# A change to a kernel

A Trainium2 kernel in raw Bass. Each change is traced through the code before it is run; then its result is given, and at the end why.

## The inputs

From the reference program:

~~~python
D_MODEL = 1024
BATCH = 1
SEQ = 256
DEPTH = 2
MIX_WIDTH = D_MODEL
M_HEADS = 4
M_HEAD_DIM = (MIX_WIDTH // 2) // M_HEADS
M_WIDTH = M_HEADS * M_HEAD_DIM
A_HEADS = 8
A_HEAD_DIM = (MIX_WIDTH - M_WIDTH) // A_HEADS
A_WIDTH = A_HEADS * A_HEAD_DIM
D_FF = 4 * D_MODEL
CONV_WIDTH = 5
M_CHUNK = 64
DILATED_PATTERNS = ((128, 1), (512, 4), (2048, 16))
BAND_BLOCK = 64
ROPE_THETA = 10000.0
NORM_EPS = 1e-6
NEG_INF = -1e30
IN_SPLITS = (M_WIDTH, M_WIDTH, M_WIDTH, M_WIDTH, 2 * M_HEADS, 2 * M_HEADS, A_WIDTH, A_WIDTH, A_WIDTH)
IN_WIDTH = 4 * M_WIDTH + 4 * M_HEADS + 3 * A_WIDTH
N_MIXERS = 2
POOL_WINDOWS = (2, 4, 8, 16)
POOL_GROUPS = len(POOL_WINDOWS)
POOL_GROUP_DIM = D_MODEL // POOL_GROUPS
N_HEADS = 16
N_KV_GROUPS = 4
HEADS_PER_GROUP = N_HEADS // N_KV_GROUPS
HEAD_DIM = D_MODEL // N_HEADS
Q_DIM = N_HEADS * HEAD_DIM
KV_DIM = N_KV_GROUPS * HEAD_DIM
N_BRANCHES = 3
IN_PROJ_DIM = Q_DIM + 2 * N_BRANCHES * KV_DIM + N_BRANCHES * N_HEADS
CMP_STRIDE = 16
def setup_inputs(seed=0):
    out = dict(first_inputs(seed))
    for name, value in second_inputs(seed + 1).items():
        if name != "x":
            out[name + "_2"] = value
    return out
def setup_inputs(seed=0):
    import zlib
    import numpy as np
    out = dict(_drawn_inputs(seed))
    spreads = {}
    factors = {'gate_i_b': 8.0,
     'head_norm_g': 3.848,
     'nsa_pe_k_2': 8.0,
     'nsa_w1_k_2': 3.085,
     'nsa_w2_k_2': 3.171,
     'nsa_pe_v_2': 3.909}
    for name, (base, spread) in spreads.items():
        noise = np.random.default_rng([zlib.crc32(name.encode()), seed]).standard_normal(out[name].shape)
        drawn = base * np.exp(spread * noise) if base else spread * noise
        out[name] = __import__('jax').numpy.asarray(drawn.astype(out[name].dtype))
    for name, factor in factors.items():
        out[name] = (out[name] * factor).astype(out[name].dtype)
    return out
~~~

## The kernel

This version passes the check below. Parts that the changes do not touch are left out, as marked.

~~~python
import math
from contextlib import ExitStack
import numpy as np
import concourse.bass as bass
from concourse import mybir
F32 = mybir.dt.float32
F32R = mybir.dt.float32r
I32 = mybir.dt.int32
ALU = mybir.AluOpType
ACT = mybir.ActivationFunctionType
AX = mybir.AxisListType
P = 128
S = 256
D = 1024
KB = D // P
# ... lines 16 to 21 left out
FE = 3584
# ... lines 23 to 26 left out
    def add(name, a):
        nonlocal n
        a = np.asarray(a, np.float32).reshape(P, -1)
        at[name] = (n, a.shape[1])
        parts.append(a)
        n += a.shape[1]
# ... lines 33 to 67 left out
class Op:
    def __init__(self, eng, fn, waits, part):
        self.eng, self.fn, self.waits, self.part = eng, fn, waits, part
        self.used = self.own = False
        self.extra = 0
        self.unit = None
        self.sem = self.value = None
class Mark:
    def __init__(self, sem, value):
        self.sem, self.value = sem, value
class End:
    def __init__(self, part, eng):
        self.part, self.eng = part, eng
        self.sem = self.value = None
def flat(w):
    return [v for u in w for v in flat(u)] if isinstance(w, (list, tuple)) else [w]
class Queues:
    def __init__(self, nc, sems):
        self.nc, self.sems = nc, sems
        self.parts = ["first"]
        self.part = "first"
        self.q = {}
        self.last = {}
        self.dcount = {}
        self.ends = []
    def enter(self, part):
        self.part = part
        self.parts.append(part)
        self.last = {}
    def end(self, name, eng):
        m = End(name, eng)
        self.ends.append(m)
        return m
    def add(self, eng, fn, waits, chain, own=None):
        ws = []
        for w in waits:
            ws += flat(w)
        ws = [w for w in ws if w is not None]
        prev = self.last.get(eng)
        if chain and prev is not None:
            ws.append(prev)
        for w in ws:
            if isinstance(w, Op):
                w.used = True
        op = Op(eng, fn, ws, self.part)
        if own is not None:
            op.sem, op.value, op.own = own[0], own[1], True
        self.q.setdefault((self.part, eng), []).append(op)
        if chain:
            self.last[eng] = op
        return op
    def pe(self, fn, *w, own=None):
        return self.add("tensor", fn, w, False, own)
    def v(self, fn, *w):
# ... lines 122 to 127 stand in the diff
        return Mark(sem, n)
    def number(self):
        count = {}
        after = {}
        for part in self.parts:
            side = part[1] if isinstance(part, tuple) else None
# ... lines 134 to 157 stand in the diff
            count = ends
            for m in self.ends:
                if m.part == (part[0] if side is not None else part):
                    m.sem, m.value = self.sems[m.eng], count.get(m.eng, 0)
    def emit(self, e, eng, part, seen):
        for op in self.q.get((part, eng), []):
            if op.unit is not None and op.unit >= self.n_units:
                continue
            need = {}
            for w in op.waits:
                if seen.get(w.sem, 0) < w.value:
                    need[w.sem] = max(need.get(w.sem, 0), w.value)
            for sem, value in need.items():
                e.wait_ge(sem, value)
                seen[sem] = value
            ins = op.fn(e)
            if ins is not None and (op.used or op.own):
                ins.then_inc(op.sem, 1 + op.extra)
class Banks:
# ... lines 177 to 183 left out
    def give(self, b, *ops):
        self.free[b] = list(ops)
def build(nc, d, out, tables):
    at, cons_cols, pool_cols = tables
    with ExitStack() as ctx:
        def sem(name):
# ... lines 190 to 196 stand in the diff
        LO = sb("LO", NHL * UNIT, F32R)
        cons = sb("cons", cons_cols)
        par = sb("par", 240)
        bcs = sb("bcs", 2 * D)
        X = sb("X", 2 * D)[:].rearrange("p (t n) -> p t n", t=2)
        XTH = sb("XTH", KB * S, F32R)[:].rearrange("p (k s) -> p k s", k=KB)
        XTL = sb("XTL", KB * S, F32R)[:].rearrange("p (k s) -> p k s", k=KB)
# ... lines 204 to 206 left out
        EPS = sb("EPS", 2)
        TMP2 = sb("TMP2", 512)
        AR = sb("AR", 16416)
        flag = sb("flag", N_EXP, I32)
        s_ring = [sem(f"s_ring{i}") for i in range(NSLOT)]
        s_bc = [sem(f"s_bc{i}") for i in range(2)]
        s_x2, s_id = sem("s_x2"), sem("s_id")
        s_x, s_c, s_p, s_out = sem("s_x"), sem("s_c"), sem("s_p"), sem("s_out")
        s_hi, s_lo, s_use = sem("s_hi"), sem("s_lo"), sem("s_use")
# ... lines 216 to 222 left out
        def sm(n):
            a = small[0]
            if a + n > 512:
                a = 0
            small[0] = a + n
            return SML[:, a:a + n]
# ... lines 229 to 231 left out
        held = []
        late = []
        def split(u):
            def sizes():
                src, k, n = units[u]
                return k * n
            def hi(e):
                if u >= len(units):
                    return None
                n = sizes()
                r, h = (u % NSLOT) * UNIT, (u % NHL) * UNIT
                return e.activation(HI[:, h:h + n], ring[:, r:r + n], ACT.Copy)
            def lo(e):
                if u >= len(units):
                    return None
                n = sizes()
                r, h = (u % NSLOT) * UNIT, (u % NHL) * UNIT
                return e.tensor_tensor(LO[:, h:h + n], ring[:, r:r + n],
                                       HI[:, h:h + n].bitcast(F32), ALU.subtract)
            loaded = Mark(s_ring[u % NSLOT], 16 * (u // NSLOT + 1))
            used = Mark(s_use, u - NHL + 1)
            q.add("scalar", hi, (loaded, used), False, own=(s_hi, u + 1)).unit = u
            q.add("vector", lo, (Mark(s_hi, u + 1),), False, own=(s_lo, u + 1)).unit = u
# ... lines 255 to 262 stand in the diff
                units.append((src, k, n))
            if u == 0:
                for v in range(AHEAD):
                    split(v)
            held.append(u + AHEAD)
            if not defer:
                flush()
            h = (u % NHL) * UNIT
            view = lambda t: t[:, h:h + k * n].rearrange("p (k n) -> p k n", k=k)
            return view(HI), view(LO), Mark(s_lo, u + 1), (s_use, u + 1)
# ... lines 273 to 282 left out
        def of(ready, t):
            return ready[t] if isinstance(ready, dict) else ready
        def gemm_cols(w, a, b, nt, ready, swap=0, major=False, mid=None, banks=None):
            n = b - a
            kk = 4 if n > 256 else 8
# ... lines 288 to 290 left out
            def part(k0, t):
                hv, lv, mk, own = us[k0 // kk]
                _, bank, fr = banks[t]
                ts = slice((t ^ swap) * P, (t ^ swap) * P + P)
                return q.pe(group3(bank[:, 0:n], [
                    (XTH[:, k0 + k, ts], XTL[:, k0 + k, ts], hv[:, k, :], lv[:, k, :])
                    for k in range(kk)], k0 == 0, k0 + kk == KB),
# ... lines 298 to 304 stand in the diff
                    get(k0)
                for t in range(nt):
                    for k0 in range(0, KB, kk):
# ... lines 308 to 313 stand in the diff
                    for t in range(nt):
                        ops[t] = part(k0, t)
                    for f in (mid or {}).get(k0 // kk, ()):
                        f()
            return [(bk[0], bk[1][:, 0:n], ops[t]) for t, bk in enumerate(banks)]
        def gemm_rows(w, a, kb, hb, nt, acc, start, stop, ready, major=False):
            us, ops = [], {}
            def part(k0, t):
                hv, lv, mk, own = us[k0 // 2]
                ts = slice(t * P, t * P + P)
                for nh in range(2):
                    bk = acc[t * 2 + nh]
                    ns = slice(nh * 512, nh * 512 + 512)
                    first = start and k0 == 0
                    ops[t * 2 + nh] = q.pe(group3(psum[:, bk, :], [
                        (HTH[:, hb, k0 + k, ts], HTL[:, hb, k0 + k, ts], hv[:, k, ns],
                         lv[:, k, ns]) for k in range(2)], first, stop and k0 + 2 == kb),
                        ready, mk, acc_free[bk] if first else None,
                        own=own if (t, nh) == (nt - 1, 1) else None)
            def get(k0):
                us.append(unit(w[a + k0 * P:a + (k0 + 2) * P, :].rearrange("(k p) n -> p k n", p=P),
                               2, D, major and k0 + 2 == kb))
            if major:
# ... lines 337 to 346 left out
            return [ops[i] for i in sorted(ops)]
        bc_n = [0]
        bc_free = [None] * 2
        def bcast(src, n):
            i = bc_n[0] % 2
            bc_n[0] += 1
            dst = bcs[:, i * D:i * D + n]
# ... lines 354 to 379 left out
        BA = [4, 5, 6, 7]
# ... lines 381 to 388 left out
        def bc3(ap, n, axis=2):
            a = ap.unsqueeze(axis)
            sh = list(a.shape)
            sh[axis] = n
            return a.to_broadcast(sh)
        def to_cols(src, dst, nblk, ready):
            for tt in range(2):
                for k0 in range(0, nblk, 4):
# ... lines 397 to 402 left out
                    pv = bank.rearrange("p (k s) -> p k s", k=4)
# ... lines 404 to 407 left out
        def split_tile(src, tt, ready):
            op = None
            for k0 in range(0, KB, 4):
# ... lines 411 to 416 left out
                pv = bank.rearrange("p (k s) -> p k s", k=4)
# ... lines 418 to 424 left out
        def split_both(rows, ready):
            done = {}
            def tile(t):
                done[t] = split_tile(lambda k: rows[:, t, k * P:(k + 1) * P], t, ready[t])
            tile(0)
            late.append(lambda: tile(1))
            return done
        ROWS = AR[:, 0:2048].rearrange("p (t n) -> p t n", t=2)
        def norm(kind, g, b, source, cols=True, loaded=None):
# ... lines 434 to 436 left out
            stat, ops = {}, {}
            dst = ROWS if kind == "rms" and cols else X
# ... lines 439 to 449 left out
            def apply(t):
                st, o = stat[t]
                x, r, mv = X[:, t, :], sm(1), sm(2)
                if kind == "ln":
                    o = q.v(lambda e: e.bn_aggr(mv, st), o)
                    o = q.a(lambda e: e.activation(r, mv[:, 1:2], ACT.Sqrt, bias=EPS[:, 0:1]), o)
                    q.v(lambda e: e.scalar_tensor_tensor(x, x, mv[:, 0:1], gv, ALU.subtract,
                                                         ALU.mult), mg)
                    q.v(lambda e: e.reciprocal(r, r), o)
                    ops[t] = q.v(lambda e: e.scalar_tensor_tensor(x, x, r, bv, ALU.mult, ALU.add),
                                 mb)
                else:
                    o = q.v(lambda e: e.tensor_tensor(mv[:, 0:1], st[:, 0:1], st[:, 1:2], ALU.add), o)
                    o = q.a(lambda e: e.activation(r, mv[:, 0:1], ACT.Sqrt, scale=1.0 / D,
                                                   bias=EPS[:, 1:2]), o)
                    q.v(lambda e: e.reciprocal(r, r), o)
                    ops[t] = q.v(lambda e: e.scalar_tensor_tensor(
                        dst[:, t, :], x, r, gv, ALU.mult, ALU.mult), mg)
            def turn(t):
                if cols:
                    done[t] = split_tile(lambda k: dst[:, t, k * P:(k + 1) * P], t, ops[t])
# ... lines 471 to 473 left out
            flush()
            gather(1)
            turn(0)
            apply(1)
            late.append(lambda: turn(1))
            bdone(gi, ops[1])
            if kind == "ln":
# ... lines 481 to 496 stand in the diff
            for nh in range(2):
                for tt, r in enumerate(gemm_cols(w, nh * 512, nh * 512 + 512, 2, yt_ready,
                                                 major=True, banks=[BA[nh], BA[2 + nh]])):
                    out[(tt, nh)] = r
            def source(tt, nh):
                k, bank, o = out[(tt, nh)]
                xs = X[:, tt, nh * 512:nh * 512 + 512]
                op = q.v(lambda e: e.scalar_tensor_tensor(
                    xs, xs, alpha, bank, ALU.mult, ALU.add), o)
# ... lines 506 to 509 left out
        def network(nt, chunks, wu, second, wd, acc, ready, swap=0, mid=None):
# ... lines 511 to 513 left out
            def up(c):
# ... lines 515 to 517 left out
                for tt, (k, bank, o) in enumerate(
                        gemm_cols(wu, a, a + n, nt, ready, swap, nt == 2 and c == 0)):
# ... lines 520 to 523 left out
                    parts.append(op)
                    if not second:
                        op = q.v(lambda e, g=g: e.tensor_tensor(g, g, g, ALU.mult), op)
                        hh[(c, tt)] = op
                if second:
                    for tt, (k, bank, o) in enumerate(
                            gemm_cols(wu, second + a, second + a + n, nt, ready, swap)):
# ... lines 531 to 535 left out
            def turn(c):
                a, n = chunks[c]
                hb = c % 2
                nb = n // P
                for tt in range(nt):
# ... lines 541 to 547 left out
                    pv = bank[:, 0:n].rearrange("p (j s) -> p j s", j=nb)
# ... lines 549 to 581 left out
        def softmax_block(bank, nk, nh, mask, cnt, scale, W, fr_b, o):
            pv = bank.rearrange("p (h k) -> p h k", h=nh)
            w3 = W.rearrange("p (h k) -> p h k", h=nh)
            mx, l = sm(nh), sm(nh)
            rd = q.v(lambda e: e.scalar_tensor_tensor(w3, pv, scale, bc3(mask, nh, 1),
# ... lines 587 to 594 left out
        def transposed_block(blocks, PT, o, fr_pt):
            b, bank, fr = B4.take()
            nb = len(blocks)
# ... lines 598 to 605 left out
        def attention(nblk, qT, kz, v, mask, causal, W4, PT2, obanks, ready, heads, mid=None):
# ... lines 607 to 610 left out
            def weigh(n):
                qt, b = todo[n]
                nk = P if (causal and qt == 0) else S
                L = res[qt][0]
                k, bank, fr = B4.take()
                o = mms(k, bank[:, 0:2 * nk], [(qT[:, b, qt * P:(qt + 1) * P],
                                                kz(b)[:, :, 0:nk])], ready, fr)
                W = W4[:, n % 4, 0:2 * nk]
                w3 = W.rearrange("p (h k) -> p h k", h=2)
                nm = sm(2)
                rd = q.v(lambda e: e.scalar_tensor_tensor(
                    w3, bank[:, 0:2 * nk].rearrange("p (h k) -> p h k", h=2), 0.125,
                    bc3(mask[:, qt, 0:nk], 2, 1), ALU.mult, ALU.add), o, wfree[n % 4])
                B4.give(k, rd)
                o = q.v(lambda e: e.tensor_reduce(nm, w3, AX.X, ALU.max, negate=True))
                for h in range(2):
                    o2 = q.a(lambda e, h=h: e.activation(
                        w3[:, h, :], w3[:, h, :], ACT.Exp, bias=nm[:, h:h + 1],
                        accum_out=L[:, 2 * b + h:2 * b + h + 1]), o)
                probs[n] = W, nk // P, o2
# ... lines 631 to 636 left out
            def gather(n):
                qt, b = todo[n]
                kt = probs[n][1]
                for h in range(2):
# ... lines 641 to 644 left out
                    last = mms(ob, psum[:, ob, col:col + 64],
# ... lines 646 to 660 left out
        def hybrid(l, source):
# ... lines 662 to 664 left out
            A = lambda a, n: AR[:, a:a + n]
# ... lines 666 to 668 left out
            kz = A(2080, 2048).rearrange("p (b h s) -> p b h s", b=4, h=2)
            qk = A(2080, 2048).rearrange("p (b s) -> p b s", b=8)
            mv, mo = two(A(4128, 1024)), two(A(5152, 1024))
# ... lines 672 to 675 left out
            Y = two(A(10272, 2048))
# ... lines 677 to 679 left out
            HM = Y[:, :, 0:512]
            TM = A(15392, 1024)
# ... lines 682 to 691 left out
            def conv(part):
# ... lines 693 to 704 left out
                for j in range(part * 4, part * 4 + 4):
                    q.v(lambda e, j=j: e.tensor_scalar(
                        qk[:, j, :], pad[:, j, 0:S], cw[:, l, j, 0:1], None, ALU.mult), c, m_p)
                    for k in range(1, 5):
                        o2 = q.v(lambda e, j=j, k=k: e.scalar_tensor_tensor(
# ... lines 710 to 736 left out
            conv_done, qk_op = conv(1)
# ... lines 738 to 751 left out
            o = q.v(lambda e: e.tensor_tensor(CC, G[:, :, 0:8], BB, ALU.subtract))
            cc_op = o
            for tt, (k, bank, o) in enumerate(gemm_cols(w_in, 1536, 2048, 2, xr)):
                mo_op = q.a(lambda e, tt=tt, bank=bank: e.activation(
                    mo[:, tt, :], bank, ACT.Sigmoid), o)
# ... lines 757 to 766 left out
            for qt in range(2):
                for hp in range(2):
                    b, bank, fr = B4.take()
                    def sc(e, qt=qt, hp=hp, bank=bank):
                        for h in range(2):
                            hd = hp * 2 + h
                            ins = e.matmul(bank[:, h * S:(h + 1) * S],
# ... lines 774 to 780 stand in the diff
                    B4.give(b, qs_op)
            todo = [(dr, qt) for dr in range(2) for qt in range(2)]
            ranges = ((0, P), (0, S), (0, S), (P, S))
            wf, ptf = [None, None], [None, None]
            logw, multiplied, turned = {}, {}, {}
            def weigh(n):
                dr, qt = todo[n]
                k0, k1 = ranges[n]
                nk = k1 - k0
                cbb = BA[dr * 2:dr * 2 + 2]
                if qt == 0:
                    def cb(e):
                        for h in range(4):
                            ins = e.matmul(
                                psum[:, cbb[h // 2], (h % 2) * S:(h % 2) * S + S],
                                lhsT=ident[0:8, dr * 4 + h:dr * 4 + h + 1].to_broadcast([8, P]),
                                rhs=CT, start=True, stop=True)
                        return ins
                    cbo[dr] = q.pe(cb, ct_op, acc_free[cbb[0]], acc_free[cbb[1]])
                mask = C2("mask_b" if dr else "mask_f")
                W = W2[:, n % 2, 0:4 * nk]
                w3 = W.rearrange("p (h k) -> p h k", h=4)
                nm, en = sm(4), sm(4)
                for hp in range(2):
                    pv = psum[:, cbb[hp], :].rearrange("p (h k) -> p h k", h=2)
                    acc_free[cbb[hp]] = q.v(lambda e, hp=hp, pv=pv: e.tensor_tensor(
                        w3[:, hp * 2:hp * 2 + 2, :], pv[:, :, k0:k1],
                        bc3(mask[:, qt, k0:k1], 2, 1), ALU.add), cbo[dr], wf[n % 2])
                o = q.v(lambda e: e.tensor_reduce(nm, w3, AX.X, ALU.max, negate=True))
                o3 = q.v(lambda e: e.tensor_tensor(
                    en, nm, BB[:, qt, dr * 4:dr * 4 + 4], ALU.subtract))
                for h in range(4):
                    o2 = q.a(lambda e, h=h: e.activation(
                        w3[:, h, :], w3[:, h, :], ACT.Exp, bias=nm[:, h:h + 1]), o)
                o3 = q.a(lambda e: e.activation(en, en, ACT.Exp), o3)
                logw[n] = W, w3, en, o3
            def products(n):
                dr, qt = todo[n]
                k0, k1 = ranges[n]
                W, w3, en, o3 = logw[n]
                den, ad = sm(4), sm(4)
                qv = qks[:, qt, :].rearrange("p (h k) -> p h k", h=4)
                for h in range(4):
                    w_op = q.v(lambda e, h=h: e.scalar_tensor_tensor(
                        w3[:, h, :], w3[:, h, :], 1.0, qv[:, h, k0:k1], ALU.mult, ALU.mult,
                        accum_out=den[:, h:h + 1]), o3, qs_op)
                q.v(lambda e: e.scalar_tensor_tensor(ad, den, -1.0, den, ALU.mult, ALU.max))
                q.v(lambda e: e.tensor_tensor(en, en, ad, ALU.max))
                q.v(lambda e: e.reciprocal(en, en))
                multiplied[n] = w_op
# ... lines 831 to 843 left out
            def gather(n):
# ... lines 845 to 859 left out
                hm = HM[:, qt, :].rearrange("p (h k) -> p h k", h=4)
                if dr == 0:
                    r = q.v(lambda e: e.tensor_tensor(hm, ov, bc3(en, P), ALU.mult), o)
                else:
                    tm = TM[:, 0:512].rearrange("p (h k) -> p h k", h=4)
                    r = q.v(lambda e: e.tensor_tensor(tm, ov, bc3(en, P), ALU.mult), o)
                    q.v(lambda e: e.tensor_tensor(hm, hm, tm, ALU.add))
# ... lines 867 to 870 left out
            weigh(0)
            mids = {2064: {0: stage((products, 0))},
                    2576: {0: stage((turn, 0), (products, 1)), 1: stage((gather, 0))}}
            for dst, c0 in ((aq, 2064), (ak, 2576)):
                for tt, (k, bank, o) in enumerate(gemm_cols(w_in, c0, c0 + 512, 2, xr, mid=mids[c0])):
                    rd, aop = rope(bank.rearrange("p (h c) -> p h c", h=8),
                                   dst[:, tt, :].rearrange("p (h c) -> p h c", h=8), 8,
                                   C2("cos")[:, tt, :], C2("sin")[:, tt, :], TM[:, 0:512], o, m_c)
                    B4.give(k, rd)
                weigh(1 + (c0 > 2064))
            for tt, (k, bank, o) in enumerate(gemm_cols(
                    w_in, 3088, 3600, 2, xr,
# ... lines 883 to 895 stand in the diff
                def go(e, tt=tt, bank=bank):
                    for j in range(4):
                        ins = e.transpose(bank[:, j * P:(j + 1) * P], ak[:, tt, j * P:(j + 1) * P],
                                          ident)
                    return ins
                t = q.pe(go, aop, fr)
                pv = bank.rearrange("p (k s) -> p k s", k=4)
# ... lines 903 to 927 stand in the diff
                ob = (BA[0], BA[2])[qt]
                y_ops[qt] = acc_free[ob] = q.v(lambda e: e.tensor_tensor(
                    Y[:, qt, 512:1024].rearrange("p (h c) -> p h c", h=8),
# ... lines 931 to 938 stand in the diff
                load_pool(xop)
            last = network(2, [(c * 512, 512) for c in range(8)], d["w_up"][l], 0, d["w_down"][l],
                           BA, xr)
            return residual(1.0, last)
        pool_in = {}
        def load_pool(ready):
            for name, a, n, src in (("sc", 8704, D, d["pool_scale_2"][0].partition_broadcast(P)),
                                    ("pm", 10752, 2048, d["poolm"])):
                pool_in[name] = AR[:, a:a + n], q.dma("gpsimd", s_p, AR[:, a:a + n], src, ready)
            pw = AR[:, 6656:8704].rearrange("p (g n) -> p g n", g=8)
            pool_in["pw"] = pw, q.dma("gpsimd", s_c, pw, d["pool_w_2"][0].rearrange(
                "g (c p) n -> p (g c) n", p=P), ready)
        def pool_layer(source):
            ready = list(norm("rms", d["final_g"], None, source, False)[0].values())
            sc, ms = pool_in["sc"]
# ... lines 954 to 957 left out
            for kp in range(4):
                b, bank, fr = B4.take()
                def go(e, kp=kp, bank=bank):
                    for h in range(2):
                        k = kp * 2 + h
                        for jt in range(2):
                            ins = e.matmul(bank[:, h * S:(h + 1) * S],
                                           lhsT=X[:, jt, k * P:(k + 1) * P], rhs=pm[:, jt, k // 2, :],
                                           start=jt == 0, stop=jt == 1)
                    return ins
                o = q.pe(go, ready, mk, fr)
# ... lines 969 to 984 left out
            def mixed(tt, nh):
                b, bank, o = outs[(tt, nh)]
                t = AR[:, 4096:4608]
                xs = X[:, tt, nh * 512:nh * 512 + 512]
                r = q.v(lambda e: e.tensor_tensor(t, bank, sc[:, nh * 512:nh * 512 + 512],
                                                  ALU.mult), o, ms)
                B4.give(b, r)
                return q.v(lambda e: e.scalar_tensor_tensor(xs, xs, ALPHA, t, ALU.mult, ALU.add))
            xc, _ = norm("ln", d["ln_g_2"][0, 0], d["ln_b_2"][0, 0], mixed)
# ... lines 994 to 999 stand in the diff
            two = lambda r: r.rearrange("p (t n) -> p t n", t=2)
            Q = two(A(0, 2048))
            KZ = [A(0, 2048).rearrange("p (g h s) -> p g h s", g=4, h=2),
                  A(2048, 2048).rearrange("p (g h s) -> p g h s", g=4, h=2)]
# ... lines 1004 to 1007 left out
            Y = two(A(8192, 2048))
# ... lines 1009 to 1011 left out
            TM = A(14336, 1024)
# ... lines 1013 to 1016 left out
            VBD = A(15744, 256).rearrange("p (g c) -> p g c", g=4)
# ... lines 1018 to 1021 left out
            for nh in range(2):
                for tt, (k, bank, o) in enumerate(gemm_cols(
                        w_in, nh * 512, nh * 512 + 512, 2, xc, major=nh == 0)):
                    rd, q_op = rope(bank.rearrange("p (h c) -> p h c", h=8),
                                    Q[:, tt, nh * 512:nh * 512 + 512].rearrange("p (h c) -> p h c", h=8),
                                    8, C2("cos")[:, tt, :], C2("sin")[:, tt, :], TM[:, 0:512], o)
# ... lines 1028 to 1036 left out
            qt_op = to_cols(lambda tt, k: Q[:, tt, k * P:(k + 1) * P],
                            lambda k0, nb, tt: qT[:, k0:k0 + nb, tt * P:(tt + 1) * P], 8,
                            [q_op, c_op])
            for kind, a in enumerate((1536, 2048)):
                for tt, (k, bank, o) in enumerate(gemm_cols(w_in, a, a + 512, 2, xc)):
                    kd = dup(KR[kind][:, tt, :])
                    rd, o2 = rope(bank[:, 0:256].rearrange("p (h c) -> p h c", h=4),
# ... lines 1044 to 1053 left out
            def both(hv, lv, src, *w):
                h = q.a(lambda e: e.activation(hv, src, ACT.Copy), *w)
                return q.v(lambda e: e.tensor_tensor(lv, src, hv.bitcast(F32), ALU.subtract), h)
            for kind in range(2):
                pe3 = bc3(PR(("pek", "pev")[kind]), 2)
                both(CBH[:, kind, :, 60:62], CBL[:, kind, :, 60:62], pe3, m_p, gt_op)
                for gp in range(2):
# ... lines 1061 to 1070 left out
                    pv = bank.rearrange("p (g n r c) -> p g n r c", g=2, n=16, r=8)
                    todo = []
                    for c in range(2):
                        ps = slice(64 * c, 64 * c + 64)
                        for a in range(2):
                            cv = [z[ps, kind, 8 * a:8 * a + 8, gp * 30:gp * 30 + 30].rearrange(
                                "p r (g n) -> p r g n", g=2) for z in (CBH, CBL)]
                            src = pv[ps, :, a:a + 15, :, c].rearrange("p g n r -> p r g n")
                            todo.append((cv, src))
                    for cv, src in todo:
                        h = q.a(lambda e, cv=cv, src=src: e.activation(cv[0], src, ACT.Copy), t)
                    for cv, src in todo:
                        cb_op = q.v(lambda e, cv=cv, src=src: e.tensor_tensor(
                            cv[1], src, cv[0].bitcast(F32), ALU.subtract), h)
# ... lines 1085 to 1091 stand in the diff
                        for g in range(4):
                            ins = e.transpose(bank[:, g * P:(g + 1) * P],
                                              KR[kind][:, tt, g * P:(g + 1) * P], ident)
                        return ins
                    t = q.pe(go, k_op, fr)
                    pv = bank.rearrange("p (k s) -> p k s", k=4)
# ... lines 1098 to 1104 stand in the diff
            z_op = q.v(lambda e: e.memset(VBD, 0.0))
            for kind, (w1n, w2n, pen) in enumerate((("nsa_w1_k_2", "nsa_w2_k_2", "pek"),
                                                    ("nsa_w1_v_2", "nsa_w2_v_2", "pev"))):
                w1h, w1l, mk, own1 = unit(d[w1n][0].rearrange("(r p) n -> p r n", p=P), 16, P)
                w2h, w2l, mk2, own2 = unit(d[w2n][0].unsqueeze(1), 1, 64)
# ... lines 1110 to 1119 left out
                pc = sm(1)
# ... lines 1121 to 1154 left out
            for qt in range(2):
                b, bank, fr = B4.take()
                def sc(e, qt=qt, bank=bank):
# ... lines 1158 to 1179 left out
                for xp in range(2):
# ... lines 1181 to 1188 left out
                    for x in range(2):
                        yv = Y[:, qt, :].rearrange("p (g x c) -> p g x c", g=4, x=4)[:, :, xp * 2 + x, :]
                        glv = gl.rearrange("p (g x) -> p g x", g=4)[:, :, xp * 2 + x]
                        y_op = q.v(lambda e, yv=yv, glv=glv, bank=bank, x=x: e.tensor_tensor(
                            yv, bank[:, x * 256:x * 256 + 256].rearrange("p (g c) -> p g c", g=4),
                            bc3(glv, 64), ALU.mult), o)
                    B4.give(b, y_op)
            y_ops = {}
            for kind in range(2):
                def heads(qt, L, last, kind=kind):
                    q.v(lambda e: e.reciprocal(L, L), last)
                    q.v(lambda e: e.tensor_tensor(
                        L, L, GT[:, qt, :].rearrange("p (h b) -> p h b", b=3)[:, :, 1 + kind],
                        ALU.mult))
                    for hb in range(2):
                        ob = BA[qt * 2 + hb]
                        tm = TM[:, 0:512].rearrange("p (h c) -> p h c", h=8)
                        acc_free[ob] = q.v(lambda e, ob=ob, hb=hb, tm=tm: e.tensor_tensor(
                            tm, psum[:, ob, :].rearrange("p (h c) -> p h c", h=8),
                            bc3(L[:, hb * 8:hb * 8 + 8], 64), ALU.mult), last)
                        y_ops[qt] = q.v(lambda e, hb=hb: e.tensor_tensor(
                            Y[:, qt, hb * 512:hb * 512 + 512], Y[:, qt, hb * 512:hb * 512 + 512],
                            TM[:, 0:512], ALU.add))
                attention(8, qT, lambda b, kind=kind: KZ[kind][:, b // 2, :, :],
                          lambda i, h, kind=kind: V[kind][:, i, (h // 4) * 64:(h // 4) * 64 + 64],
                          C2("mask_f"), True, W4, PT2, [BA[0:2], BA[2:4]],
# ... lines 1215 to 1220 stand in the diff
        SEL = A_(2816, 16).rearrange("p (t n) -> p t n", t=2)
        CMB = A_(2832, 16).rearrange("p (t n) -> p t n", t=2)
        POS = A_(2848, 16).rearrange("p (t n) -> p t n", t=2)
        LG = A_(2864, 16).rearrange("p (t n) -> p t n", t=2)
        EQ = A_(2880, 128)
        EQ2 = A_(3008, 128)
        RK = A_(3136, 16).rearrange("p (t n) -> p t n", t=2)
        PL = A_(6144, 2 * 2 * S).rearrange("p (b t n) -> p b t n", b=2, t=2)
# ... lines 1229 to 1231 left out
        def route(xc):
            for tt, (k, bank, o) in enumerate(gemm_cols(
                    d["moe_router_2"][0], 0, 8, 2, xc, major=True)):
# ... lines 1235 to 1237 left out
            for tt in range(2):
                lg = LG[:, tt, :]
                a = bc3(lg, 8, 1)
                b = bc3(lg, 8, 2)
# ... lines 1242 to 1246 left out
                q.v(lambda e, m3=m3: e.tensor_tensor(m3, bc3(idx, 8, 1), bc3(idx, 8, 2), ALU.is_lt))
                q.v(lambda e, m2=m2, m3=m3: e.tensor_tensor(m2, m2, m3, ALU.mult))
                q.v(lambda e, m=m, m2=m2: e.tensor_tensor(m, m, m2, ALU.add))
                q.v(lambda e, m=m, tt=tt: e.tensor_reduce(RK[:, tt, :], m, AX.X, ALU.add))
                q.v(lambda e, tt=tt: e.tensor_scalar(SEL[:, tt, :], RK[:, tt, :], 1.5, None, ALU.is_lt))
                mx, s = sm(1), sm(1)
                q.v(lambda e, lg=lg, mx=mx: e.tensor_reduce(mx, lg, AX.X, ALU.max))
                o = q.v(lambda e, lg=lg, mx=mx, tt=tt: e.tensor_scalar(
                    CMB[:, tt, :], lg, mx, None, ALU.subtract))
# ... lines 1256 to 1298 left out
        def fetch(x, st, half, *ready):
            hs = slice(half * P, half * P + P)
            for k0 in range(0, KB, 4):
# ... lines 1302 to 1311 left out
                pv = bank.rearrange("p (k s) -> p k s", k=4)
# ... lines 1313 to 1334 left out
        def expert(x, nt, ready):
# ... lines 1336 to 1342 left out
            def before():
                if x > 0:
                    free.append(scatter(x - 1, 0, pair(x - 1), [ready, before_last]))
                if x + 1 < N_EXP:
                    lists(x + 1)
            def residue():
                for tt in range(2):
                    q.v(lambda e, tt=tt: e.scalar_tensor_tensor(
                        YA[:, tt, :], X[:, tt, :], ALPHA, YA[:, tt, :], ALU.mult, ALU.add))
# ... lines 1352 to 1357 left out
            last = network(nt, [(c * 512, 512) for c in range(7)], d["moe_w_gu_2"][0, x], FE,
                           d["moe_w_down_2"][0, x], acc, done, half, mid)
            flush()
            if nt == 2:
                scatter(x, 1, pair(x + 1), last)
        def settle(name):
            ends = [q.end(name, "vector"), q.end(name, "scalar"), q.end(name, "tensor")]
            for b in range(8):
                B4.free[b] = ends
                acc_free[b] = ends
            return ends
        q.v(lambda e: e.memset(EPS[:, 0:1], 1e-5))
        q.v(lambda e: e.memset(EPS[:, 1:2], 1e-6))
        op = hybrid(0, lambda t, nh: m_x[t])
        op = hybrid(1, op)
        op = pool_layer(op)
        op = nsa(op)
        f_op = route(op)
        f_op.used = True
# ... lines 1377 to 1384 stand in the diff
                unit_n[0], B4.n = state
                B4.free = {b: ends for b in range(8)}
                for b in range(8):
                    acc_free[b] = ends
                q.enter((f"expert{x}", side))
                expert(x, side + 1, ends)
            B4.n = 0
            ends = settle(f"expert{x}")
        q.enter("last")
        x7 = {}
        def scattered(t, nh):
            x, acc, done = N_EXP - 1, pair(N_EXP - 1), [ends, Mark(s_use, unit_n[0])]
# ... lines 1397 to 1403 left out
            return q.v(lambda e: e.tensor_tensor(X[:, t, ns], YA[:, t, ns], bank, ALU.add), o)
        outs, op = norm("ln", d["ln_g_2"][1, 1], d["ln_b_2"][1, 1], scattered, False)
        q.part = "first"
        for u, (src, k, n) in enumerate(units):
            i = u % NSLOT
            q.dma("sync", s_ring[i], ring[:, i * UNIT:i * UNIT + k * n].rearrange(
                "p (k n) -> p k n", k=k), src, Mark(s_lo, u - NSLOT + 1))
        for t in range(2):
            q.dma("sync", s_out, out[0, t * P:(t + 1) * P, :], X[:, t, :], outs[t])
# ... lines 1413 to 1415 left out
        def run(eng, e):
            seen = {}
            branches = eng in ("tensor", "vector", "scalar")
            q.emit(e, eng, "first", seen)
            if branches:
                e.wait_ge(f_op.sem, f_op.value)
# ... lines 1422 to 1475 left out
~~~

## The check

Each version is built for the chip and then run in the instruction-level simulator with its race detector on. The run must end, and the outputs must be finite and agree with the reference within bounds. A version can fail by a data race, a semaphore race, a deadlock, NaN or inf, wrong values, a read of memory that it has not written, or a refusal by the build. The simulator fills memory that was never written with NaN and refuses most reads of bytes that still belong to an earlier tile.

## Change 1, to the kernel above

~~~diff
--- before.py
+++ after.py
@@ -122,6 +122,8 @@
         return self.add("vector", fn, w, True)
     def a(self, fn, *w):
         return self.add("scalar", fn, w, True)
+    def p(self, fn, *w):
+        return self.add("gpsimd", fn, w, False)
     def dma(self, eng, sem, out, in_, *w):
         n = self.dcount[sem] = self.dcount.get(sem, 0) + 16
         self.add(eng, lambda e: e.dma_start(out, in_).then_inc(sem, 16), w, False)
@@ -134,24 +136,25 @@
             if side is None or side == 0:
                 base = dict(count)
             ends = {}
-            for eng in ("tensor", "vector", "scalar"):
+            for eng in ("tensor", "vector", "scalar", "gpsimd"):
                 n = base.get(eng, 0)
                 ops = [o for o in self.q.get((part, eng), []) if not o.own]
-                if ops:
+                if ops and eng != "gpsimd":
                     ops[-1].used = True
                 for op in ops:
                     if op.used:
                         n += 1
                         op.sem, op.value = self.sems[eng], n
                 ends[eng] = n
-                if side is not None:
+                if side is not None and ops:
                     after[(part, eng)] = (ops[-1], n)
             if side == 1:
                 for eng in ends:
                     hi = max(ends[eng], first_ends[eng])
                     for p in ((part[0], 0), part):
-                        op, n = after[(p, eng)]
-                        op.extra = hi - n
+                        if (p, eng) in after:
+                            op, n = after[(p, eng)]
+                            op.extra = hi - n
                     ends[eng] = hi
             elif side == 0:
                 first_ends = dict(ends)
@@ -190,7 +193,8 @@
             return ctx.enter_context(nc.semaphore(name))
         def sb(name, cols, dt=F32, rows=P):
             return ctx.enter_context(nc.sbuf_tensor(name, [rows, cols], dt))
-        q = Queues(nc, {e: sem(f"s_{e}") for e in ("tensor", "vector", "scalar")})
+        q = Queues(nc, {e: sem(f"s_{e}") for e in ("tensor", "vector", "scalar",
+                                                             "gpsimd")})
         psum = ctx.enter_context(nc.psum_tensor("psum", [P, 8, 512], F32))
         ring = sb("ring", NSLOT * UNIT)
         HI = sb("HI", NHL * UNIT, F32R)
@@ -255,8 +259,9 @@
         def flush():
             while held:
                 split(held.pop(0))
-        def unit(src, k, n, defer=False):
-            flush()
+        def unit(src, k, n, defer=False, keep=False):
+            if not keep:
+                flush()
             u = unit_n[0]
             unit_n[0] += 1
             if u == len(units):
@@ -298,7 +303,7 @@
                     of(ready, t), mk, fr if k0 == 0 else None, own=own if t == nt - 1 else None)
             def get(k0):
                 us.append(unit(w[k0 * P:(k0 + kk) * P, a:b].rearrange("(k p) n -> p k n", p=P),
-                               kk, n, major and k0 + kk == KB))
+                               kk, n, major, major and k0 > 0))
             ops = {}
             if major:
                 for k0 in range(0, KB, kk):
@@ -308,6 +313,8 @@
                         ops[t] = part(k0, t)
                     while late:
                         late.pop(0)()
+                    while t == 0 and len(held) > 1:
+                        split(held.pop(0))
             else:
                 for k0 in range(0, KB, kk):
                     get(k0)
@@ -481,16 +488,16 @@
                 bdone(bi, ops[1])
             return (done if cols else ops), ops[1]
         def rope(src, dst, nh, cos, sin, tmp, *ready):
-            s1, s2 = src[:, :, 0:32], src[:, :, 32:64]
             o1, o2 = dst[:, :, 0:32], dst[:, :, 32:64]
             t = tmp[:, 0:nh * 64].rearrange("p (h c) -> p h c", h=nh)
-            cb, nb = bc3(cos, nh, 1), bc3(sin, nh, 1)
-            q.v(lambda e: e.tensor_tensor(o1, s1, cb, ALU.mult), *ready)
-            q.v(lambda e: e.tensor_tensor(o2, s2, cb, ALU.mult))
-            q.v(lambda e: e.tensor_tensor(t[:, :, 0:32], s2, nb, ALU.mult))
-            last = q.v(lambda e: e.tensor_tensor(t[:, :, 32:64], s1, nb, ALU.mult))
-            q.v(lambda e: e.tensor_tensor(o1, o1, t[:, :, 0:32], ALU.subtract))
-            op = q.v(lambda e: e.tensor_tensor(o2, o2, t[:, :, 32:64], ALU.add))
+            def all4(ap):
+                return ap.rearrange("p h (x c) -> p h x c", x=2)
+            def rep4(ap):
+                return ap.unsqueeze(1).unsqueeze(1).to_broadcast([P, nh, 2, 32])
+            q.v(lambda e: e.tensor_tensor(all4(dst), all4(src), rep4(cos), ALU.mult), *ready)
+            last = q.v(lambda e: e.tensor_tensor(all4(t), all4(src), rep4(sin), ALU.mult))
+            q.v(lambda e: e.tensor_tensor(o1, o1, t[:, :, 32:64], ALU.subtract))
+            op = q.v(lambda e: e.tensor_tensor(o2, o2, t[:, :, 0:32], ALU.add))
             return last, op
         def project_out(w, yt_ready, alpha):
             out = {}
@@ -774,7 +781,7 @@
                                            lhsT=qk[:, hd, qt * P:(qt + 1) * P],
                                            rhs=qk[:, 4 + hd, :], start=True, stop=True)
                         return ins
-                    o = q.pe(sc, qk_op, fr)
+                    o = sc_done = q.pe(sc, qk_op, fr)
                     qs_op = q.a(lambda e, qt=qt, hp=hp, bank=bank: e.activation(
                         qks[:, qt, hp * 512:(hp + 1) * 512], bank, ACT.Copy,
                         scale=1.0 / math.sqrt(128.0)), o, conv_done)
@@ -883,13 +890,12 @@
                     mid={0: stage((turn, 1), (products, 2)), 1: stage((gather, 1))})):
                 av_op = q.a(lambda e, tt=tt, bank=bank: e.activation(av[:, tt, :], bank, ACT.Copy), o)
                 B4.give(k, av_op)
-            weigh(3)
             qt_op = to_cols(lambda tt, k: aq[:, tt, k * P:(k + 1) * P],
                             lambda k0, nb, tt: qT[:, k0:k0 + nb, tt * P:(tt + 1) * P], 4, aop)
             turn(2)
-            products(3)
+            weigh(3)
             gather(2)
-            z_op = q.v(lambda e: e.memset(kz, 0.0), qs_op)
+            z_op = q.p(lambda e: e.memset(kz, 0.0), sc_done)
             kz_ops = []
             for tt in range(2):
                 b, bank, fr = B4.take()
@@ -903,25 +909,32 @@
                 kz_ops.append(q.a(lambda e, tt=tt, pv=pv: e.activation(
                     kz[0:64, :, 0, tt * P:(tt + 1) * P], pv[0:64], ACT.Copy), t, z_op))
                 kz_ops.append(q.v(lambda e, tt=tt, pv=pv: e.tensor_copy(
-                    kz[64:128, :, 1, tt * P:(tt + 1) * P], pv[64:128]), t))
+                    kz[64:128, :, 1, tt * P:(tt + 1) * P], pv[64:128]), t, z_op))
                 B4.give(b, *kz_ops[-2:])
+            products(3)
             turn(3)
             gather(3)
             gi, hg, mg = bcast(d["head_norm_g"][l], 512)
+            hn = sm(8)
+            scaled = {}
             def head_norm(qt):
                 hm = HM[:, qt, :].rearrange("p (h k) -> p h k", h=4)
                 tm = TM[:, 0:512].rearrange("p (h k) -> p h k", h=4)
-                ss = sm(4)
                 q.v(lambda e: e.tensor_tensor(tm, hm, hm, ALU.mult))
-                o = q.v(lambda e: e.tensor_reduce(ss, tm, AX.X, ALU.add))
-                o = q.a(lambda e: e.activation(ss, ss, ACT.Sqrt, scale=1.0 / P, bias=EPS[:, 1:2]), o)
-                q.v(lambda e: e.reciprocal(ss, ss), o)
-                q.v(lambda e: e.tensor_tensor(hm, hm, bc3(ss, P), ALU.mult))
+                q.v(lambda e: e.tensor_reduce(hn[:, qt * 4:qt * 4 + 4], tm, AX.X, ALU.add))
                 o = q.v(lambda e: e.tensor_tensor(HM[:, qt, :], HM[:, qt, :], hg, ALU.mult),
                         mg, mo_op)
-                q.v(lambda e: e.tensor_tensor(
-                    Y[:, qt, 0:512], HM[:, qt, :], mo[:, qt, :], ALU.mult))
                 bdone(gi, o)
+                return q.v(lambda e: e.tensor_tensor(
+                    HM[:, qt, :], HM[:, qt, :], mo[:, qt, :], ALU.mult))
+            def head_scale():
+                o = head_norm(1)
+                o = q.a(lambda e: e.activation(hn, hn, ACT.Sqrt, scale=1.0 / P, bias=EPS[:, 1:2]), o)
+                q.v(lambda e: e.reciprocal(hn, hn), o)
+                for qt in range(2):
+                    hm = HM[:, qt, :].rearrange("p (h k) -> p h k", h=4)
+                    scaled[0] = q.v(lambda e, hm=hm, qt=qt: e.tensor_tensor(
+                        hm, hm, bc3(hn[:, qt * 4:qt * 4 + 4], P), ALU.mult))
             y_ops = {}
             def heads(qt, L, last):
                 q.v(lambda e: e.reciprocal(L, L), last)
@@ -931,8 +944,8 @@
                     psum[:, ob, :].rearrange("p (h c) -> p h c", h=8), bc3(L, 64), ALU.mult), last)
             attention(4, qT, lambda b: kz[:, b, :, :], lambda i, h: av[:, i, h * 64:h * 64 + 64],
                             C2("mask_a"), False, W4, PT2, [[BA[0]], [BA[2]]], [kz_ops, av_op, qt_op], heads,
-                      {1: lambda: head_norm(0), 4: lambda: head_norm(1)})
-            yt = split_both(Y, y_ops)
+                      {4: lambda: head_norm(0), 7: head_scale})
+            yt = split_both(Y, {t: [y_ops[t], scaled[0]] for t in range(2)})
             xo = project_out(d["w_out"][l], yt, 1.0)
             xr, xop = norm("rms", d["norm2_g"][l], None, xo)
             if l == 1:
@@ -994,6 +1007,7 @@
             chunks = [(c * 512, min(512, FF2 - c * 512)) for c in range(6)]
             last = network(2, chunks, d["ffn_w_gu_2"][0], FF2, d["ffn_w_down_2"][0], BA, xc)
             return norm("ln", d["ln_g_2"][0, 1], d["ln_b_2"][0, 1], residual(ALPHA, last))[0]
+        cleared = []
         def nsa(xc):
             w_in = d["nsa_w_in_2"][0]
             A = lambda a, n: AR[:, a:a + n]
@@ -1085,7 +1099,7 @@
                     B4.give(b, cb_op)
             kz_ops = []
             for kind in range(2):
-                z_op = q.v(lambda e, kind=kind: e.memset(KZ[kind], 0.0), qt_op)
+                z_op = q.p(lambda e, kind=kind: e.memset(KZ[kind], 0.0), qt_op)
                 for tt in range(2):
                     b, bank, fr = B4.take()
                     def go(e, kind=kind, tt=tt, bank=bank):
@@ -1098,7 +1112,7 @@
                     kz_ops.append(q.a(lambda e, kind=kind, tt=tt, pv=pv: e.activation(
                         KZ[kind][0:64, :, 0, tt * P:(tt + 1) * P], pv[0:64], ACT.Copy), t, z_op))
                     kz_ops.append(q.v(lambda e, kind=kind, tt=tt, pv=pv: e.tensor_copy(
-                        KZ[kind][64:128, :, 1, tt * P:(tt + 1) * P], pv[64:128]), t))
+                        KZ[kind][64:128, :, 1, tt * P:(tt + 1) * P], pv[64:128]), t, z_op))
                     B4.give(b, *kz_ops[-2:])
             q.v(lambda e: e.memset(HID, 0.0))
             q.v(lambda e: e.memset(KZC, 0.0))
@@ -1215,6 +1229,7 @@
                           [kz_ops, v_op, qt_op] if kind == 0 else list(y_ops.values()), heads)
             yt = split_both(Y, y_ops)
             xo = project_out(d["nsa_w_out_2"][0], yt, ALPHA)
+            cleared.append(q.p(lambda e: e.memset(YA, 0.0), yt[0]))
             return norm("ln", d["ln_g_2"][1, 0], d["ln_b_2"][1, 0], xo)[0]
         A_ = lambda a, n: AR[:, a:a + n]
         YA = A_(0, 2048).rearrange("p (t n) -> p t n", t=2)
@@ -1377,8 +1392,7 @@
         lists(0)
         turn_lists(0)
         fetch(0, 0, 0, pl_done[0])
-        q.v(lambda e: e.memset(YA, 0.0))
-        ends = settle("first")
+        ends = settle("first") + cleared
         for x in range(N_EXP):
             state = unit_n[0], B4.n
             for side in range(2):
~~~

### Trace

1. Hunks in order.
 - `p`: a gpsimd compute helper, unchained.
 - `number`: counts gpsimd ops on a new semaphore `s_gpsimd`, and guards `after`.
 - `sems`: one more semaphore.
 - `unit`/`get`/the major loop: both units of a major gemm are now held, and one split is issued after `late` at t == 0.
 - `rope`: six vector ops become four with 4-D views.
 - `sc_done`: names the last score matmul.
 - `weigh(3)`, `products(3)`: moved later.
 - `kz` memset (AR 2080:4128): goes to gpsimd, and the `kz[64:128]` copy gains `z_op`.
 - Head norm: one sqrt over `hn` (8 columns), scaling applied last; `split_both` waits on it.
 - nsa `KZ` memsets (AR 0:4096) go to gpsimd.
 - `YA` memset (AR 0:2048) goes to gpsimd after `yt[0]`, and `ends` includes it.

2. Numbering. Does a gpsimd DMA get a second increment? `dma` discards the Op from `self.add`, so its `used` stays False. The guard `if ops and eng != "gpsimd"` stops the last op being forced used, so only memsets with waiters count: hybrid(0) 1, hybrid(1) 2, `KZ[0]` 3, `KZ[1]` 4, `YA` 5. Each has a waiter, since `add` marks every Op found in waits. The Trainium skill (GPSIMD) says a Pool instruction completes when all eight cores are done, and the PSUM page calls that queue strict FIFO, so a value n covers the earlier memsets too. In expert parts with no gpsimd op, `(p, eng) in after` is False and both sides keep the same total. That closes.

3. Held splits. Take a major gemm with n = 512, kk = 4, units u and u+1. `get(0)` flushes and holds u+AHEAD; `get(4)` has keep=True and holds u+1+AHEAD. PE queues t = 0 for both units, then `late` queues tile 1, then one split is queued, then PE t = 1. Can the split block? `hi` for u+AHEAD waits `s_use >= u+AHEAD-NHL+1`. The old code queued this split before `late`. Had that value been u+1, it would have needed PE at t = 1, which needs `late` behind it on scalar. So the passing order implies AHEAD <= NHL-1, and the new, later split waits on earlier units only.

4. The opposite danger: is u+1 already split when PE reads it at t = 0? With AHEAD = 1 its split would sit behind `late`, whose transposes sit behind PE's wait for `s_lo`, giving a cycle. With AHEAD >= 2, u+1 was split earlier. The constants are in omitted lines, so this stays open. For the router, kk = 8 gives one unit, `len(held) > 1` is false, and the later flush acts as before. For project_out's second gemm, `get(0)` flushes the remaining held split, which waits only for earlier use.

5. Rope. `all4(dst)` gives [s1·cos, s2·cos]; `t` gives [s1·sin, s2·sin]. Then o1 = s1·cos − `t[32:64]` = s1·cos − s2·sin, and o2 = s2·cos + `t[0:32]` = s2·cos + s1·sin. Both are right. Are the patterns legal? There are three free dimensions, the same as the existing `p r g n` tensor_tensor into CBL. One operand is in PSUM (`src`), the other in SBUF, as the one-PSUM-input rule asks. `last` is the second op, the last reader of the bank, so `B4.give(k, rd)` is sound. The chain in `v` orders the RAW on `t`.

6. Hybrid reordering. `weigh(3)` writes W2 slot 1 after `wf[1]`, which comes from an earlier turn in the av gemm. It still precedes `gather(2)`, so any bank release through `acc_free` is in place. `products(3)` reads `w3`, `en` and `qks`, and still comes before `turn(3)`. Is `qks` damaged by the kz memset now running ahead? `qks` is evacuated from the first bank while later `sc` matmuls still read `qk`, so it cannot lie in qk's bytes, which are kz's. `en` from `sm` survives: only 8 of 512 columns are handed out in between.

7. The kz memset may start as soon as `sc_done` fires, while aq, ak and av are still being produced. `qk` and `kz` are both `A(2080, 2048)`. Earlier score matmuls finish before the last, since matmuls complete in program order. The conv writes are behind `qk_op`, which PE waited on. `mv` and `mo` start at 4128. ak, av and W slot 1 are live across the old memset, so they are not in kz. aq's placement is not printed. Its PE readers were not covered by the old explicit wait `qs_op` either, though vector order may have covered them. Both copies into kz now carry `z_op`, so zeros land first, and attention waits `kz_ops`.

8. Head norm. `hn[:, qt*4:...]` is reduced from the raw `hm`, before `hg` and `mo` multiply it. One Sqrt with scale 1/P and eps runs after `head_norm(1)`, and the reciprocal waits on it. Multiplying by it last is the same product. Both columns of `hn` are written by then: `head_norm(0)` runs at mid 4, `head_scale` at 7. With 2 × 4 blocks n runs at least 0..7, so 7 is a valid trip, though mid's dispatch is omitted. `scaled[0]` is the qt = 1 op, later on vector than qt = 0, so it covers both tiles. `flat` handles the nested list.

9. nsa KZ. `KZ[0]` overlays Q; `qt_op` follows every Q transpose and, through `q_op`, every Q write. `KZ[1]` (2048:4096) formerly also stood behind all earlier vector work, `cb_op` included; now it stands behind `qt_op` only. Could the raw compression rows, read by transposes after `qt_op`, lie there? Their address is in omitted lines. `CBH`, `KR[1]` and V are read after the old memset and so cannot be there. No printed line of `nsa` puts another buffer in that range, so this remains a risk, not a finding.

10. YA. AR 0:2048 is `KZ[0]`, last read by kind 0 attention. `yt[0]` waits `y_ops[0]`, overwritten by kind 1, and its own PE transposes follow all kind 0 matmuls. `norm("ln", ...)` writes X rather than `ROWS`, another user of 0:2048. Router buffers printed start at 2816. In expert 0, `B4.free`, `acc_free` and `ready` all take `ends`, including `cleared`. `settle` used its shorter list, but the loop overwrites both `B4.free` and `acc_free` before `expert`. `residue` is then reached only after bank-taking PE work or `ready`.

11. Gpsimd queue deadlock: the memsets wait on ops created earlier, and DMAs on that queue are created in program order, so no printed cycle appears. A memset on GPSIMD into SBUF is a legal operation with no PSUM operand.

12. Weighing. No printed line gives a fault. The riskiest new access is the `KZ[1]` memset, freed from vector order; it is closed only by `qt_op` and by the absence of any alias printed in `nsa`. Behind it comes the held split, sound if AHEAD >= 2. The forecast is a pass, with a data race as the main alternative.

Verdict before the run: it passes the check (chance of passing: 69 in 100).

### Result

The version passed the check.

## Why change 1 passed

A near version failed with a data race:

~~~text
RaceCondition: Single-core race (core 0)
WRITE(AR) without proper synchronization with prior op WRITE(AR) which is Pool instruction #13, but this WRITE is only synchronized with Pool instructions through #4.
Prior Instruction I-31389 :  PL Memset wait:S[s_tensor]>=19 out=[dt.float32@AR_set+2080:[[16416, 128], [1, 2048]]] mode=Const constant=0  update:S[s_gpsimd]++1
Current Instruction I-21424 : DVE TensorCopy wait:S[s_vector]>=121 out=[dt.float32@AR_set+1052960:[[16416, 64], [512, 4], [1, 128]]] in=[dt.float32@psum_set+263168:[[4096, 64], [1, 512]]]  update:S[s_vector]++1
~~~

From that version to this one:

~~~diff
--- before.py
+++ after.py
@@ -910,5 +910,5 @@
                     kz[0:64, :, 0, tt * P:(tt + 1) * P], pv[0:64], ACT.Copy), t, z_op))
                 kz_ops.append(q.v(lambda e, tt=tt, pv=pv: e.tensor_copy(
-                    kz[64:128, :, 1, tt * P:(tt + 1) * P], pv[64:128]), t))
+                    kz[64:128, :, 1, tt * P:(tt + 1) * P], pv[64:128]), t, z_op))
                 B4.give(b, *kz_ops[-2:])
             products(3)
@@ -917,4 +917,5 @@
             gi, hg, mg = bcast(d["head_norm_g"][l], 512)
             hn = sm(8)
+            scaled = {}
             def head_norm(qt):
                 hm = HM[:, qt, :].rearrange("p (h k) -> p h k", h=4)
@@ -933,5 +934,5 @@
                 for qt in range(2):
                     hm = HM[:, qt, :].rearrange("p (h k) -> p h k", h=4)
-                    q.v(lambda e, hm=hm, qt=qt: e.tensor_tensor(
+                    scaled[0] = q.v(lambda e, hm=hm, qt=qt: e.tensor_tensor(
                         hm, hm, bc3(hn[:, qt * 4:qt * 4 + 4], P), ALU.mult))
             y_ops = {}
@@ -945,5 +946,5 @@
                             C2("mask_a"), False, W4, PT2, [[BA[0]], [BA[2]]], [kz_ops, av_op, qt_op], heads,
                       {4: lambda: head_norm(0), 7: head_scale})
-            yt = split_both(Y, y_ops)
+            yt = split_both(Y, {t: [y_ops[t], scaled[0]] for t in range(2)})
             xo = project_out(d["w_out"][l], yt, 1.0)
             xr, xop = norm("rms", d["norm2_g"][l], None, xo)
@@ -1112,5 +1113,5 @@
                         KZ[kind][0:64, :, 0, tt * P:(tt + 1) * P], pv[0:64], ACT.Copy), t, z_op))
                     kz_ops.append(q.v(lambda e, kind=kind, tt=tt, pv=pv: e.tensor_copy(
-                        KZ[kind][64:128, :, 1, tt * P:(tt + 1) * P], pv[64:128]), t))
+                        KZ[kind][64:128, :, 1, tt * P:(tt + 1) * P], pv[64:128]), t, z_op))
                     B4.give(b, *kz_ops[-2:])
             q.v(lambda e: e.memset(HID, 0.0))
~~~

The weakest place is the zeroing of `kz`. `q.p(lambda e: e.memset(kz, 0.0), sc_done)` now runs on gpsimd, so the vector chain in `add` no longer puts it before the vector copy into the same bytes. In the kernel before the change the memset was `q.v`, and that chain protected a copy that waited only on `t`.

The near version kept that wait, while the scalar copy already had `t, z_op`. Its message names Pool Memset I-31389 at AR+2080, 2048 columns, against DVE TensorCopy I-21424 at AR+1052960. With 64 partitions of 16416 columns taken off, the latter is column 2336, which is 2080 + 256: `h = 1`, `tt = 0`, partitions 64 on. The copy was synchronized with Pool only through #4, the memset being #13. `t, z_op` on the vector copy supplies the missing order.

The `KZ[kind]` copy in `nsa` has the same shape and gets the same wait; its failure alone was not run. The rule is from the code and the message: engines are ordered only by waits, and `chain` covers one engine. The start of the memset is held by `sc_done`, since the Trainium skill (TensorE) has matmuls complete in program order and that op is the last reader of `qk`.

On a chip. No chip run of this version is shown, and a pass in the simulator leaves that open.

The trace in hindsight. The forecast was right. Step 7 decided it: "Both copies into kz now carry `z_op`, so zeros land first".
One phrase there is false: "`mv` and `mo` start at 4128". Only `mv` does; `A(5152, 1024)` puts `mo` at 5152, and neither touches 2080:4128.
The pass shows that the omitted AHEAD and NHL admit the held splits of steps 3 and 4, and that the checker saw no race on aq (step 7) or on `KZ[1]` (step 9). Step 8 leaned on the omitted `mid` dispatch, and its "Both columns of `hn`" is false: `hn` has eight columns, and the two calls of `head_norm` write four each. Step 12 ranked `KZ[1]` as riskiest, while the near version broke at the hybrid `kz` copy.

To carry over. When a memset moves from a chained engine to another queue, give every later writer and reader of those bytes, on each engine, a path of waits to it, including the one on the old engine that the chain used to cover. Check its start against the last access of whatever shared the bytes.
